# A change to a kernel

A Trainium2 kernel in Tile. Each change is traced through the code before it is run; then its result is given, and at the end why.

## The inputs

From the reference program:

~~~python
D_MODEL = 1024
BATCH = 1
SEQ = 256
DEPTH = 1
DEC_BATCH = 1
DEC_SEQ = 1024
PAST_LEN = 128
N_GROUPS = 4
D_POOL = D_MODEL
D_CONV = D_MODEL
D_FNET = D_MODEL
G_POOL = D_POOL // N_GROUPS
G_FNET = D_FNET // N_GROUPS
POOL_WINDOWS = (2, 4, 8, 16)
CONV_WIDTH = 31
CONV_PAD = CONV_WIDTH // 2
D_FF = 4 * D_MODEL
D_PLE = 256
N_BRANCH = 3
D_IN = D_POOL + 2 * D_CONV + D_FNET + N_BRANCH * D_MODEL
SPLITS = (D_POOL, D_POOL + 2 * D_CONV, D_POOL + 2 * D_CONV + D_FNET)
EPS = 1e-6
kernel_name = "hybrid_pool_conv_fourier_encoder"
_first_inputs = setup_inputs
_narrow_inputs = setup_inputs
~~~

The reference program's inputs, by name, type and shape:

~~~text
x_prompt: float32 [1, 256, 1024]
x_sample: float32 [1, 1024, 1024]
p_prompt: float32 [1, 1, 256, 256]
p_sample: float32 [1, 1, 1024, 256]
norm_mix_g: float32 [1, 1024]
w_in: float32 [1, 1024, 7168]
b_gate: float32 [1, 3072]
pool_w: float32 [1, 4, 256, 256]
pool_scale: float32 [1, 1024]
conv_w: float32 [1, 31, 1024]
conv_b: float32 [1, 1024]
conv_ln_g: float32 [1, 1024]
conv_ln_b: float32 [1, 1024]
conv_out_w: float32 [1, 1024, 1024]
fnet_w: float32 [1, 4, 256, 256]
w_o: float32 [1, 1024, 1024]
norm_ff_g: float32 [1, 1024]
w_ff1: float32 [1, 1024, 4096]
w_ff2: float32 [1, 4096, 1024]
norm_ple_g: float32 [1, 1024]
w_ple_gate: float32 [1, 1024, 1024]
w_ple_proj: float32 [1, 256, 1024]
final_norm_g: float32 [1024]
~~~

## The kernel

This version passes the check below. Parts that the changes do not touch are left out, as marked.

~~~python
from collections import deque
import numpy as np
import concourse.bass as bass
import concourse.tile as tile
from concourse import mybir
F32 = mybir.dt.float32
F32R = mybir.dt.float32r
AF = mybir.ActivationFunctionType
ALU = mybir.AluOpType
P = 128
KT = 8
S = 1024
R = 256
T = S + R
SLOT = 1288
WIDE = 1328
GAP = 15
TAPS = 31
CW = S + GAP + R
NB = ((0, 512), (512, 512), (1024, 256))
EW, OW = 642, 638
EPS = 1e-6
V_GMIX, V_GFF, V_GPLE, V_GFIN, V_BG, V_PS, V_CB, V_LG, V_LB, V_CWT = 0, 8, 16, 24, 32, 56, 64, 72, 80, 88
NV = V_CWT + KT * TAPS
NEDGE = 4 * 40
NCONST = NV + P + 10 + 1 + 4 + NEDGE
class Weights:
    def __init__(self, nc, pool, units):
        self.nc, self.pool, self.units = nc, pool, units
        self.raw, self.split = {}, {}
        self.loaded = self.prepared = self.at = 0
    def load(self, upto, parts=1):
        todo = []
        while self.loaded < min(upto, len(self.units)):
            i = self.loaded
            if self.units[i][1] is not None:
                self.raw[i] = self.pool.tile([P, 1024], F32, tag="wr", bufs=2, name=f"wr{i}")
# ... lines 38 to 46 left out
    def load_into(self, tiles):
        for t in tiles:
            self.nc.sync.dma_start(out=t[:, :1024], in_=self.units[self.loaded][1])
            self.raw[self.loaded] = t[:, :1024]
            self.loaded += 1
    def prepare_parts(self, parts):
        raw = self.raw.pop(self.prepared)
        hi, lo = self.operands()
        for c in range(0, 1024, 1024 // parts):
            cols = slice(c, c + 1024 // parts)
            self.nc.vector.tensor_copy(out=hi[:, cols], in_=raw[:, cols])
            self.nc.vector.tensor_tensor(out=lo[:, cols], in0=raw[:, cols], in1=hi[:, cols].bitcast(F32),
                                         op=ALU.subtract)
            yield
    def operands(self):
        i = self.prepared
        self.prepared += 1
        self.split[i] = tuple(self.pool.tile([P, 1024], F32R, tag=t, bufs=3, name=f"{t}{i}") for t in ("wh", "wl"))
        return self.split[i]
    def prepare(self, upto):
        nc = self.nc
        while self.prepared < min(upto, len(self.units)):
# ... lines 69 to 77 left out
            (nc.gpsimd if eng in "pq" else nc.vector).tensor_tensor(
                out=lo, in0=raw, in1=hi[:, :].bitcast(F32), op=ALU.subtract)
    def next(self, ahead=2, loads=3):
        i = self.at
        self.at += 1
        self.prepare(i + 1 + ahead)
        self.load(i + loads + ahead)
        return self.split.pop(i)
def trunk_tile(tc, nc, a):
    from contextlib import ExitStack
    with ExitStack() as ctx:
        _trunk(ctx, tc, nc, a)
def _trunk(ctx, tc, nc, a):
    cp = ctx.enter_context(tc.tile_pool(name="const", bufs=1))
    wp = ctx.enter_context(tc.tile_pool(name="wts", bufs=2))
    bp = ctx.enter_context(tc.tile_pool(name="big", bufs=1))
    dp = ctx.enter_context(tc.tile_pool(name="spill", bufs=1, space=bass.MemoryType.DRAM))
    pm = ctx.enter_context(tc.tile_pool(name="pm", bufs=2, space=bass.MemoryType.PSUM))
    pq = ctx.enter_context(tc.tile_pool(name="pq", bufs=2, space=bass.MemoryType.PSUM))
    ctx.enter_context(tc.manual_schedule(engines={mybir.EngineType.SP}))
    dve, act, pe, pool, sp = nc.vector, nc.scalar, nc.tensor, nc.gpsimd, nc.sync
    BUFS = dict(R=16, F=8, v=2, c=2, q=2, s=3)
    count = [0]
    def slot(tag, dt=F32, name="x"):
        count[0] += 1
        cols = WIDE if tag in "vc" else SLOT
        return bp.tile([P, cols], dt, tag=tag, bufs=BUFS[tag], name=f"{name}{count[0]}")
    def spill(cols, name):
        count[0] += 1
        return dp.tile([P, cols], F32, tag=f"{name}{count[0]}", name=f"d_{name}{count[0]}")
    def mm_psum():
        count[0] += 1
        return pm.tile([P, 1536], F32, tag="mm", name=f"mm{count[0]}")
    def sm_psum():
        count[0] += 1
        return pq.tile([P, 512], F32, tag="sm", name=f"sm{count[0]}")
    def f32(ap):
        return ap.bitcast(F32)
    cst = cp.tile([P, NCONST], F32, name="cst")
# ... lines 117 to 123 left out
    last_scale = cst[:, o:o + 4].rearrange("p (i s) -> p i s", i=2)
    o += 4
    edge = cst[:, o:o + NEDGE]
    mean_col = cp.tile([P, 1], F32, name="mean_col")
    dve.memset(mean_col, 1.0 / 1024.0)
    def vec(base, i):
        return cst[:, base + i:base + i + 1]
    bg = deque()
    def pump(budget):
        while bg and budget > 0:
            try:
                budget -= next(bg[0])
            except StopIteration:
                bg.popleft()
    def drain():
        pump(1e9)
    def passes(ps, w, x, wc, xo, blocks, first, last, between=None):
        (wh, wl), (xh, xl) = w, x
        for n, (ww, xx) in enumerate(((wh, xh), (wh, xl), (wl, xh))):
            for po, xb, size in blocks:
                ins = pe.matmul(ps[:, po:po + size], ww[:, wc:wc + P], xx[:, xo + xb:xo + xb + size],
                                start=first and n == 0, stop=last and n == 2)
                if between:
                    next(between, None)
        return ins
    TB = tuple((b, b, n) for b, n in NB)
    def mtile(ps, w, xs, wcs, blocks=TB, xo=0, first=True, last=True):
        for j, (x, wc) in enumerate(zip(xs, wcs)):
            passes(ps, w, x, wc, xo, blocks, first and j == 0, last and j == len(xs) - 1)
    def split(src, tag, name, cols=T, lo_tag=None, eng=dve):
        hi = slot(tag, dt=F32R, name=name + "h")
        lo = slot(lo_tag or tag, dt=F32R, name=name + "l")
        act.activation(out=hi[:, :cols], in_=src[:, :cols], func=AF.Copy)
        eng.tensor_tensor(out=lo[:, :cols], in0=src[:, :cols], in1=f32(hi[:, :cols]), op=ALU.subtract)
        return hi, lo
    def token_rsqrt(ss, lo=0, hi=T):
        n = (hi - lo) // P
        pc = sm_psum()
        for _ in token_sums(pc, ss, lo, hi):
            pass
        return rsqrt_of(pc, n)
    def token_sums(pc, ss, lo=0, hi=T):
        for j in range((hi - lo) // P):
            pe.matmul(pc[:, j:j + 1], ss[:, lo + j * P:lo + (j + 1) * P], ones_col, start=True, stop=True)
            yield
    def rsqrt_of(pc, n):
        count[0] += 1
        c = cp.tile([P, 10], F32, tag="cmp", bufs=2, name=f"cmp{count[0]}")
        r = cp.tile([P, 10], F32, tag="cmr", bufs=2, name=f"cmr{count[0]}")
        dve.tensor_scalar(out=c[:, :n], in0=pc[:, :n], scalar1=1.0 / 1024.0, scalar2=EPS,
                          op0=ALU.mult, op1=ALU.add)
        pool.tensor_tensor(out=r[:, :n], in0=c[:, :n], in1=mhalf[:, :n], op=ALU.pow)
        return r
    def token_rows(r, dst, lo=0, hi=T, by_dma=True):
        n = (hi - lo) // P
        if by_dma:
# ... lines 180 to 182 left out
            rt = cp.tile([10, P], F32, tag="cmt", bufs=1, name=f"cmt{count[0]}")
            act.activation(out=rt[:n, :], in_=ps[:n, :P], func=AF.Copy)
            d = dp.tile([1, T], F32, tag=f"rt{count[0]}", name=f"d_rt{count[0]}")
# ... lines 186 to 195 left out
    def token_stat(ss, dst, by_dma=True):
        token_rows(token_rsqrt(ss), dst, by_dma=by_dma)
    def stat_steps(ss, dst, k0, k1):
        r = []
        return {k0: lambda: r.append(token_rsqrt(ss)), k1: lambda: token_rows(r[0], dst)}
# ... lines 201 to 222 left out
    def row_tile(name):
        count[0] += 1
        return cp.tile([P, T], F32, tag="rb", bufs=1, name=f"{name}_{count[0]}")
    W = Weights(nc, wp, units)
    K8 = [k * P for k in range(KT)]
    def pool_raw(b, tag):
        t = slot(tag, name="wpr")
        sp.dma_start(out=t[:, :1024], in_=a["w_pool"][b])
        return t
    PARTS = (slice(0, 512), slice(512, T)), (slice(0, T),)
# ... lines 233 to 243 left out
    F = []
# ... lines 245 to 253 left out
    ph, mw_t, mw_d, X = [], [], [], []
    ss = slot("c", name="ss")
    def square(k):
        if k == 0:
            act.activation(out=ss[:, :T], in_=F[k][:, :T], func=AF.Square)
        else:
            sq = slot("v", name="sq")
            if k == 1:
                pool.tensor_tensor(out=sq[:, :T], in0=F[k][:, :T], in1=F[k][:, :T], op=ALU.mult)
            else:
                act.activation(out=sq[:, :T], in_=F[k][:, :T], func=AF.Square)
            dve.tensor_tensor(out=ss[:, :T], in0=ss[:, :T], in1=sq[:, :T], op=ALU.add)
    def proj(ps, w, i, k, between=None):
        passes(ps, w, ph[k], k * 512 + (i % 4) * P, 0, TB, k == 0, k == 1, between)
    prj = {}
    def proj_out(i, ps):
        st = slot("R" if i < 5 else "s", name="prj")
        act.activation(out=st[:, :T], in_=ps[:, :T], func=AF.Copy)
        prj[i] = st
    def proj_spill(i):
        sp.dma_start(out=proj_d[:, i * T:(i + 1) * T], in_=prj.pop(i)[:, :T])
# ... lines 275 to 287 left out
    def channel_map_out(g, pm_, ps_):
        t = slot("cv"[g % 2], dt=F32R, name="mw")
        for src, h, l, n in ((pm_[:, :512], t[:, :512], t[:, 512:1024], 512),
                             (ps_[:4], mid[0][:4, g * 256:(g + 1) * 256], mid[1][:4, g * 256:(g + 1) * 256], 256)):
            act.activation(out=h, in_=src, func=AF.Copy)
            dve.tensor_tensor(out=l, in0=src, in1=f32(h), op=ALU.subtract)
        mw_t.append(t)
    def xn_scale(k):
        dve.scalar_tensor_tensor(out=F[k][:, :T], in0=F[k][:, :T], scalar=vec(V_GMIX, k), in1=rb,
                                 op0=ALU.mult, op1=ALU.mult)
    def pool_slots():
        return slot("R", dt=F32R, name="wph"), slot("R", dt=F32R, name="wpl")
    def pool_split(raw, hi, lo):
        dve.tensor_copy(out=hi[:, :1024], in_=raw[:, :1024])
        dve.tensor_tensor(out=lo[:, :1024], in0=raw[:, :1024], in1=f32(hi[:, :1024]), op=ALU.subtract)
    first_u = []
    def fold_step(g, h, eng=act):
        w, m = W.next(0, 1), wp[g // 2]
        ps = mm_psum()
# ... lines 307 to 332 left out
    def map_step(g, w):
        return g, *channel_map(g, w, sm_psum(), sm_psum()[:, :256])
    xnh = []
    def xn_hi(k):
        hi = slot("R", dt=F32R, name="xnh")
        xnh.append(hi)
        return act.activation(out=hi[:, :T], in_=F[k][:, :T], func=AF.Copy)
    def xn_lo(k, eng=dve):
        lo = slot("R", dt=F32R, name="xnl")
        ins = eng.tensor_tensor(out=lo[:, :T], in0=F[k][:, :T], in1=f32(xnh[k][:, :T]), op=ALU.subtract)
        X.append((xnh[k], lo))
        return ins
    E = mybir.EngineType
    with tc.manual_schedule(engines={E.PE, E.DVE, E.Activation, E.Pool}):
# ... lines 347 to 354 left out
        for _ in steps:
            pass
        ct = slot("R", dt=F32R, name="ct")
# ... lines 358 to 361 left out
        pss = [mm_psum(), mm_psum()]
        for k, blocks, inner in ((0, TB[:1], 1), (0, TB[1:], 1), (1, TB, 0)):
# ... lines 364 to 367 left out
            for j, n in order:
                ww, xx = ((wh, xh), (wl, xh), (wh, xl))[j]
                wc = k * 512 + n * P
                for po, xb, size in blocks:
                    pe.matmul(pss[n][:, po:po + size], ww[:, wc:wc + P], xx[:, xb:xb + size],
                              start=k == 0 and j == 0, stop=k == 1 and j == 2)
        square(0)
        square(1)
        proj_out(0, pss[0])
        square(2)
        pool.dma_start(out=ct[:, :1156], in_=a["dft"][4][:, :1156])
        proj_out(1, pss[1])
        square(3)
        W.load_into(raws)
        def proj_tile(i):
            ps = mm_psum()
            proj(ps, w, i, 0)
            proj(ps, w, i, 1)
            return ps
# ... lines 387 to 389 left out
        proj_out(3, proj_tile(3))
        w = W.next(0, 0)
        ps = proj_tile(4)
        square(6)
# ... lines 394 to 404 left out
        ps = mm_psum()
# ... lines 406 to 408 left out
        ps = mm_psum()
# ... lines 410 to 420 left out
        mid = [slot("q", dt=F32R, name="mid") for _ in range(2)]
        wf = W.next(0, 1)
        channel_map_out(*map_step(0, wf))
        fold_step(0, 0)
# ... lines 425 to 432 left out
        xn_scale(0)
        wf = W.next(0, 1)
        channel_map_out(*map_step(2, wf))
        xn_hi(0)
# ... lines 437 to 465 left out
        xn_scale(6)
        xn_lo(5, pool)
        xn_hi(6)
        xn_lo(6)
# ... lines 470 to 472 left out
        for t in mw_t:
            mw_d.append(spill(1024, "mw"))
            sp.dma_start(out=mw_d[-1], in_=f32(t[:, :1024]))
        wu = [W.next(0, 3), W.next(0, 3)]
        pss_u = [mm_psum(), mm_psum()]
        for k in range(10):
            for n in range(2):
                j = k - 2 * n
                if 0 <= j < KT:
                    passes(pss_u[n], wu[n], X[j], K8[j], 0, TB, j == 0, j == KT - 1)
    msp_d = dp.tile([16, 1024], F32, tag="msp", name="d_msp")
    for n, t in enumerate((mid[0], mid[1], mid[0], mid[0])):
        act.dma_start(out=msp_d[4 * n:4 * n + 4, :], in_=f32(t[:4, :1024]))
    def fold(k):
        x = F[k]
        t = slot("s", name="fold")
        act.activation(out=t[:, 0:513:512], in_=x[:, 0:513:512], func=AF.Copy)
        dve.tensor_tensor(out=t[:, 1:512], in0=x[:, 1:512], in1=x[:, 1023:512:-1], op=ALU.add)
        yield .62
        dve.tensor_tensor(out=t[:, 513:1024], in0=x[:, 1:512], in1=x[:, 1023:512:-1], op=ALU.subtract)
        yield .62
        dve.tensor_tensor(out=x[:, 513:640], in0=x[:, 1025:1152], in1=x[:, 1279:1152:-1], op=ALU.add)
        dve.tensor_tensor(out=x[:, 642:769], in0=x[:, 1025:1152], in1=x[:, 1279:1152:-1], op=ALU.subtract)
        act.activation(out=x[:, 512:642:129], in_=x[:, 1024:1153:128], func=AF.Copy)
        act.activation(out=x[:, 640:641], in_=t[:, 256:257], func=AF.Copy)
        yield .4
        dve.tensor_tensor(out=x[:, 0:256], in0=t[:, 0:256], in1=t[:, 512:256:-1], op=ALU.add)
        dve.tensor_tensor(out=x[:, 256:512], in0=t[:, 0:256], in1=t[:, 512:256:-1], op=ALU.subtract)
        yield .67
        dve.tensor_tensor(out=x[:, 769:1024], in0=t[:, 513:768], in1=t[:, 1023:768:-1], op=ALU.subtract)
        dve.tensor_tensor(out=x[:, 1024:1280], in0=t[:, 513:769], in1=t[:, 1023:767:-1], op=ALU.add)
        yield .67
    pooled_d = [None] * 8
    def pooled(i, u):
        win = 1 + i // 2
        e = edge[:, (win - 1) * 40:win * 40]
        s, lo, hi = u, 0, 1304
        bufs = [slot("c", name="w1"), slot("c", name="w2")]
# ... lines 511 to 521 left out
        for c0, c1, e0 in ((8, 16, 0), (1024, 1048, 8), (1288, 1296, 32)):
            dve.tensor_tensor(out=s[:, c0:c1], in0=s[:, c0:c1], in1=e[:, e0:e0 + c1 - c0], op=ALU.mult)
        r = bufs[win % 2]
        for c0, n, o0 in ((8, S, 0), (1040, R, S)):
            dve.scalar_tensor_tensor(out=r[:, o0:o0 + n], in0=s[:, c0:c0 + n], scalar=1.0 / (1 << win),
                                     in1=u[:, c0:c0 + n], op0=ALU.mult, op1=ALU.subtract)
        pooled_d[i] = spill(T, "pl")
        act.dma_start(out=pooled_d[i], in_=r[:, :T])
        yield 1.8
    def pair(xs, blocks=TB, between=()):
        between = dict(between)
        ws = [W.next(), W.next(1)]
        pss = [mm_psum(), mm_psum()]
        for k in range(len(xs) + 2):
            for n in range(2):
                j = k - 2 * n
                if 0 <= j < len(xs):
                    ins = passes(pss[n], ws[n], xs[j], K8[j], 0, blocks, j == 0, j == len(xs) - 1)
            if k in between:
                with tc.issue_after(ins.ins):
                    between[k]()
        return pss
    inside = {}
    def single():
        w = W.next()
        ps = mm_psum()
        for j in range(KT):
            ins = passes(ps, w, X[j], K8[j], 0, TB, j == 0, j == KT - 1)
            if j in inside:
                with tc.issue_after(ins.ins):
                    inside.pop(j)()
        return ps
    def up_evac(i, ps):
        u = slot("v", name="up")
        for c0, c1 in ((0, 8), (1032, 1040), (1296, 1304)):
            pool.memset(u[:, c0:c1], 0.0)
        act.activation(out=u[:, 8:1032], in_=ps[:, :S], func=AF.Copy)
        act.activation(out=u[:, 1040:1296], in_=ps[:, S:T], func=AF.Copy)
        return u
    gate_d = []
    def gate(i):
        ps = single()
        st = slot("s", name="gt")
        act.activation(out=st[:, :T], in_=ps[:, :T], func=AF.Sigmoid, bias=vec(V_BG, i))
        d = spill(T, "gate")
        act.dma_start(out=d, in_=st[:, :T])
        gate_d.append(d)
    Z = []
    def zsplit(k):
        Z.append(split(F[k], "svcqFFFF"[k], "z", lo_tag="svcqFFFs"[k]))
        yield 1.4
    def fold_weights(g):
        p, m = slot("s", name="wf"), slot("s", name="wf")
        act.dma_start(out=p[:, :1024], in_=w_in[16 + 2 * g])
        act.dma_start(out=m[:, :1024], in_=w_in[17 + 2 * g])
        t = row_tile("wf")
        dve.tensor_tensor(out=t[:, :1024], in0=p[:, :1024], in1=m[:, :1024], op=ALU.add)
        yield 1.14
        dve.tensor_tensor(out=m[:, :1024], in0=p[:, :1024], in1=m[:, :1024], op=ALU.subtract)
        act.dma_start(out=folded[g], in_=t[:, :1024])
        act.dma_start(out=folded[4 + g], in_=m[:, :1024])
        yield 1.14
    fold_q = [fold(k) for k in range(KT)]
    for i, ps in enumerate(pss_u):
        bg.append(pooled(7 - i, up_evac(i, ps)))
        bg.append(fold_q.pop(0))
    with tc.issue_after(last[0].ins), tc.issue_after(last[1].ins):
        pump(12)
    for i in range(2, 8):
        ps = single()
        u = up_evac(i, ps)
        bg.append(pooled(7 - i, u))
        bg.append(fold_q.pop(0))
        if i < 6:
            bg.append(fold_weights(i - 2))
        with tc.issue_after(last[0].ins), tc.issue_after(last[1].ins):
            pump(13)
    bg.extend(zsplit(k) for k in range(KT - 1))
    for i in range(2):
        gate(i)
        pump(13)
    bg.append(zsplit(KT - 1))
    drain()
    EB = ((0, 0, 322), (512, 322, 320))
    OB = ((0, 0, 320), (512, 320, 318))
    u_d = {}
    def u_evac(key, ps, blocks, cols):
        st = slot("F", dt=F32R, name="u")
        for po, xo, n in blocks:
            act.activation(out=st[:, xo:xo + n], in_=ps[:, po:po + n], func=AF.Copy)
            dve.tensor_tensor(out=st[:, cols + xo:cols + xo + n], in0=ps[:, po:po + n],
                              in1=f32(st[:, xo:xo + n]), op=ALU.subtract)
        if key == ("e", "sp"):
            d = dp.tile([16, EW], F32, tag="usp", name="d_usp")
            for r, (r0, c0) in enumerate(((0, 0), (0, 0), (0, cols), (4, 0))):
                act.dma_start(out=d[4 * r:4 * r + 4, :], in_=f32(st[r0:r0 + 4, c0:c0 + cols]))
        else:
# ... lines 619 to 621 left out
    for g in range(4):
        w = W.next()
        ps = mm_psum()
        mtile(ps, w, Z, K8, EB)
        u_evac(("e", g), ps, EB, EW)
    wh, wl = W.next()
    dve.tensor_copy(out=wh.rearrange("p (k j) -> p k j", k=KT)[:, :, 4:8],
                    in_=f32(wl.rearrange("p (k j) -> p k j", k=KT)[:, :, 0:4]))
    ps = mm_psum()
    for k in range(KT):
        for n in range(2):
            for po, xb, size in EB:
                pe.matmul(ps[:, po:po + size], wh[:, K8[k]:K8[k] + P], Z[k][n][:, xb:xb + size],
                          start=k == 0 and n == 0, stop=k == KT - 1 and n == 1)
    u_evac(("e", "sp"), ps, EB, EW)
    for g in range(4):
        w = W.next()
        ps = mm_psum()
        mtile(ps, w, Z, K8, OB, xo=EW)
        u_evac(("o", g), ps, OB, OW)
    C = [None] * 8
    lsum = []
    def conv(i, v):
        acc = [slot("c", name="acc") for _ in range(2)]
        wt = lambda tap: vec(V_CWT, i * TAPS + tap)
        dve.tensor_scalar(out=acc[0][:, :CW], in0=v[:, 0:CW], scalar1=wt(0), scalar2=vec(V_CB, i),
                          op0=ALU.mult, op1=ALU.add)
        yield .9
        dve.tensor_scalar(out=acc[1][:, :CW], in0=v[:, 1:1 + CW], scalar1=wt(1), scalar2=None, op0=ALU.mult)
        yield .9
        for tap in range(2, TAPS):
            d = acc[tap % 2]
            dve.scalar_tensor_tensor(out=d[:, :CW], in0=v[:, tap:tap + CW], scalar=wt(tap), in1=d[:, :CW],
                                     op0=ALU.mult, op1=ALU.add)
            yield 1.48
        c = slot("F", name="vc")
# ... lines 658 to 661 left out
        if i == 0:
            t = slot("q", name="lsum")
            lsum.append(t)
            act.activation(out=t[:, :T], in_=c[:, :T], func=AF.Copy)
        else:
            t = lsum[0]
            dve.tensor_tensor(out=t[:, :T], in0=t[:, :T], in1=c[:, :T], op=ALU.add)
        yield 1.4
    SW, waiting, free = [], deque(), []
    def swish_splits():
        while free and waiting:
            SW.append(split(C[waiting.popleft()], "R", "sw"))
            yield 1.4
    def layernorm():
        t = lsum[0]
        mu = slot("v", name="mu")
        def mean():
            for b, n in NB:
                ps = sm_psum()
                pe.matmul(ps[:, :n], mean_col.to_broadcast([P, P]), t[:, b:b + n], start=True, stop=True)
                act.activation(out=mu[:, b:b + n], in_=ps[:, :n], func=AF.Copy)
        inside[6] = mean
        yield 1e9
        ss = slot("v", name="lss")
        for i in range(8):
            c = C[i]
            dve.tensor_tensor(out=c[:, :T], in0=c[:, :T], in1=mu[:, :T], op=ALU.subtract)
            yield 1.4
            if i == 0:
                act.activation(out=ss[:, :T], in_=c[:, :T], func=AF.Square)
            else:
# ... lines 693 to 695 left out
                yield 1.4
        rb = row_tile("rb")
        inside.update(stat_steps(ss, rb, 2, 6))
        yield 1e9
        yield 1e9
        for i in range(8):
            c = C[i]
            dve.tensor_tensor(out=c[:, :T], in0=c[:, :T], in1=rb, op=ALU.mult)
            yield 1.4
            sg = slot("c", name="sw")
            act.activation(out=c[:, :T], in_=c[:, :T], func=AF.Identity, scale=vec(V_LG, i), bias=vec(V_LB, i))
            act.activation(out=sg[:, :T], in_=c[:, :T], func=AF.Sigmoid)
            dve.tensor_tensor(out=c[:, :T], in0=c[:, :T], in1=sg[:, :T], op=ALU.mult)
            yield 1.4
            waiting.append(i)
            yield from swish_splits()
    for i in range(8):
        pg = single()
        sg = slot("s", name="sg")
        act.activation(out=sg[:, :T], in_=pg[:, :T], func=AF.Sigmoid)
        pump(13.5)
        pa = single()
        v = slot("v", name="vp")
        for c0 in (0, GAP + S, GAP + S + GAP + R):
            pool.memset(v[:, c0:c0 + GAP], 0.0)
        dve.tensor_tensor(out=v[:, GAP:GAP + S], in0=pa[:, :S], in1=sg[:, :S], op=ALU.mult)
        dve.tensor_tensor(out=v[:, 2 * GAP + S:2 * GAP + T], in0=pa[:, S:T], in1=sg[:, S:T], op=ALU.mult)
        bg.append(conv(i, v))
        pump(12)
# ... lines 725 to 727 left out
    bg.append(layernorm())
    for i in range(16, 24):
        gate(i)
        if i == 23:
            free.append(True)
            bg.appendleft(swish_splits())
        pump(13.5)
    drain()
    def reload(d, tag="s", name="rl", cols=T, dt=F32):
        t = slot(tag, dt=dt, name=name)
        (pool if dt == F32R else sp).dma_start(out=t[:, :cols], in_=d)
        return t
    X = SW
    M = [None] * 8
    D = [None] * 4
    def dft_load(i, tag):
        D[i] = slot(tag, dt=F32R, name="dft")
        pool.dma_start(out=D[i], in_=a["dft"][i])
    def contribute(m, gt, product):
        if M[m] is None:
            M[m] = slot("F", name="m")
            product(M[m])
        else:
            product(gt)
            dve.tensor_tensor(out=M[m][:, :T], in0=M[m][:, :T], in1=gt[:, :T], op=ALU.add)
    def conv_out(m, ps, gt):
        contribute(m, gt, lambda d: dve.tensor_tensor(
            out=d[:, :T], in0=ps[:, :T], in1=gt[:, :T], op=ALU.mult))
    def pool_out(m, r, gt):
        contribute(m, gt, lambda d: dve.scalar_tensor_tensor(
            out=d[:, :T], in0=r[:, :T], scalar=vec(V_PS, m), in1=gt[:, :T], op0=ALU.mult, op1=ALU.mult))
    MW, UP = {}, {}
    def m_load(g):
        t = MW[g] = slot("v", dt=F32R, name="mw")
        pool.dma_start(out=t[:, :1024], in_=mw_d[g])
        pool.dma_start(out=t[:16, 1024:1280], in_=msp_d[:, g * 256:(g + 1) * 256])
    def u_load(par, g):
        UP[(par, g)] = reload(u_d[(par, g)], "c", "u" + par, 2 * (EW if par == "e" else OW), F32R)
    def usp_load():
        nonlocal usp
        usp = slot("R", dt=F32R, name="usp")
        pool.dma_start(out=usp[:16, :EW], in_=u_d[("e", "sp")])
    usp = None
    PAIRS = ((("e", 0), ("e", 128)), (("e", 256), ("e", 384)), (("e", 512), ("o", 0)),
             (("o", 127), ("o", 254)), (("o", 382), ("o", 510)))
    evac = []
    def channel_dft(g, loc):
        ue, uo = UP.pop(("e", g)), UP.pop(("o", g))
        mw = MW.pop(g)
        for j, pair in enumerate(PAIRS):
            ps = sm_psum()
            t = slot("R", dt=F32R, name="pp")
            for q, (par, c0) in enumerate(pair):
                out = ps[:, q * 256:(q + 1) * 256]
                u, width, mo = (ue, EW, 0) if par == "e" else (uo, OW, 256)
                for z, (uu, mm) in enumerate(((0, mo), (0, 512 + mo), (width, mo))):
                    pe.matmul(out, u[:, uu + c0:uu + c0 + P], mw[:, mm:mm + 256],
                              start=z == 0, stop=par == "o" and z == 2)
                if par == "e":
                    pe.matmul(out, usp[:16, c0:c0 + P], mw[:16, 1024:1280], start=False, stop=True)
                loc[(par, c0)] = ((t, q * 256), (t, 512 + q * 256))
            act.activation(out=t[:, :512], in_=ps[:, :512], func=AF.Copy)
            evac.append(dve.tensor_tensor(out=t[:, 512:1024], in0=ps[:, :512], in1=f32(t[:, :512]), op=ALU.subtract))
            if j == 2:
                ps = sm_psum()
                count[0] += 1
                last = loc["last"] = cp.tile([P, 8], F32, tag="last", bufs=2, name=f"last{count[0]}")
                for ct in range(2):
                    out = ps[:, 2 * ct:2 * ct + 2]
                    for z, (uu, mm) in enumerate(((0, 0), (0, 512), (EW, 0))):
                        pe.matmul(out, mw[:, mm + ct * P:mm + (ct + 1) * P], ue[:, uu + EW - 2:uu + EW],
                                  start=z == 0, stop=False)
                    pe.matmul(out, mw[:16, 1024 + ct * P:1024 + (ct + 1) * P], usp[:16, EW - 2:EW],
                              start=False, stop=True)
                for ct in range(2):
                    evac.append(dve.tensor_tensor(
                        out=last[:, 4 * ct:4 * ct + 4].rearrange("p (i s) -> p i s", i=2),
                        in0=ps[:, 2 * ct:2 * ct + 2, None].to_broadcast([P, 2, 2]), in1=last_scale, op=ALU.mult))
                if g < 3:
                    u_load("e", g + 1)
            if j == 4 and g < 3:
                u_load("o", g + 1)
            yield
    gated = []
    def gate_add(keep=0):
        while len(gated) > keep:
            m, y, gt = gated.pop(0)
            if m > 4:
                dve.tensor_tensor(out=y[:, :T], in0=y[:, :T], in1=gt[:, :T], op=ALU.mult)
            dve.tensor_tensor(out=M[m][:, :T], in0=M[m][:, :T], in1=y[:, :T], op=ALU.add)
    def position_dft(g, loc):
        for ct in range(2):
            m = 2 * g + ct
            gt = reload(gate_d[16 + m])
            ps = mm_psum()
            def tab(i, o0, n):
                return D[i][:, o0:o0 + n], D[i + 1][:, o0:o0 + n]
            def terms(out, *ts):
                for j, (key, (hi, lo)) in enumerate(ts):
                    (th, oh), (tl, ol) = loc[key]
                    for n, (t, off, c) in enumerate(((th, oh, hi), (tl, ol, hi), (th, oh, lo))):
                        pe.matmul(out, t[:, off + ct * P:off + (ct + 1) * P], c,
                                  start=j == 0 and n == 0, stop=j == len(ts) - 1 and n == 2)
            terms(ps[:, 0:258], (("e", 0), tab(0, 0, 258)), (("e", 128), tab(0, 258, 258)))
            yield
            terms(ps[:, 1024:1280], (("e", 256), tab(2, 0, 256)), (("e", 384), tab(2, 256, 256)))
            yield
            terms(ps[:, 512:768], (("o", 127), tab(0, 516, 256)), (("o", 254), tab(0, 772, 256)))
            yield
            terms(ps[:, 768:1024], (("o", 382), tab(2, 512, 256)), (("o", 510), tab(2, 768, 256)))
            yield
            terms(ps[:, 1280:1536], (("e", 512), tab(2, 1024, 256)), (("o", 0), tab(0, 1028, 256)))
            bs = slot("s", name="bs")
            act.activation(out=bs[:, :512], in_=ps[:, 512:1024], func=AF.Copy)
            y = slot("q", name="y")
            add = [loc["last"][:, 4 * ct + n:4 * ct + n + 1] for n in range(4)]
            for e in range(2):
                dve.scalar_tensor_tensor(out=y[:, 2 * e:512:4], in0=ps[:, e:256:2], scalar=add[e],
                                         in1=bs[:, e:256:2], op0=ALU.add, op1=ALU.subtract)
                dve.scalar_tensor_tensor(out=y[:, 1020 + 2 * e:512:-4], in0=ps[:, 2 - e:256:2], scalar=add[e],
                                         in1=bs[:, 2 - e:256:2], op0=ALU.add, op1=ALU.add)
            act.activation(out=y[:, 512:513], in_=ps[:, 256:257], func=AF.Identity, bias=add[0])
            dve.tensor_tensor(out=y[:, 1:512:2], in0=ps[:, 1024:1280], in1=bs[:, 256:512], op=ALU.subtract)
            evac.append(dve.tensor_tensor(out=y[:, 1023:512:-2], in0=ps[:, 1024:1280], in1=bs[:, 256:512],
                                          op=ALU.add))
            for e in range(2):
                act.activation(out=y[:, S + e:T:2], in_=ps[:, 1280 + e:1536:2], func=AF.Identity, bias=add[2 + e])
            if m < 5:
                pool.tensor_tensor(out=y[:, :T], in0=y[:, :T], in1=gt[:, :T], op=ALU.mult)
            gated.append((m, y, gt))
            yield
    steps = [("conv", 0), ("conv", 1)] + [("pool", 0), ("pool", 1)]
    steps += [s for m in range(2, 5) for s in (("conv", m), ("pool", 2 * m - 2), ("pool", 2 * m - 1))]
    steps += [("conv", m) for m in range(5, 8)]
    def step_load(kind, m):
        if kind == "conv":
            return reload(gate_d[8 + m], "s", "gt")
        return reload(pooled_d[m], "vc"[m % 2], "pl"), reload(gate_d[m], "q", "gt")
    loc = [{} for _ in range(4)]
    ahead = deque(step_load(*s) for s in steps[:2])
    for n, (kind, m) in enumerate(steps):
        if n + 2 < len(steps):
            ahead.append(step_load(*steps[n + 2]))
        now = ahead.popleft()
        if kind == "pool":
            pool_out(m, *now)
            continue
        if m == 5:
            m_load(0)
            m_load(1)
            u_load("e", 0)
            u_load("o", 0)
        if m == 7:
            first = channel_dft(0, loc[0])
            inside.update({0: lambda: (usp_load(), dft_load(0, "R")),
                           1: lambda: dft_load(1, "R"),
                           2: lambda: (dft_load(2, "R"), dft_load(3, "R"))})
            inside.update({k: lambda: next(first) for k in range(4, KT)})
        if m == 0:
            pss = pair(X)
        conv_out(m, pss[m] if m < 2 else single(), now)
    X = []
    with tc.manual_schedule(engines={mybir.EngineType.PE}):
        next(first)
        for _ in first:
            pass
        for g in range(4):
            pos = position_dft(g, loc[g])
            if g < 3:
                chan = channel_dft(g + 1, loc[g + 1])
                for n, c in enumerate("PPPPPCPCPCPCPCP"):
                    next(pos if c == "P" else chan)
                    if n in (7, 13):
                        with tc.issue_after(evac[-1].ins):
                            gate_add(int(n == 7))
                for _ in chan:
                    pass
            if g < 2:
                m_load(g + 2)
            if g == 3:
                X += [split(M[k], "R", "mg", eng=pool) for k in range(3)]
            for n, _ in enumerate(pos):
                if g == 3 and n == 4:
                    gate_add()
    X += [split(M[k], "R", "mg", eng=pool if k == 3 else dve) for k in range(3, 5)]
    gate_add()
    X += [split(M[k], "R", "mg") for k in range(5, KT)]
    H = [None] * 8
    ss = None
    def square_sum(i, ss, h, lo=0, hi=T, tag="v", sq_tag="q"):
        if ss is None:
            ss = slot(tag, name="hss")
            act.activation(out=ss[:, lo:hi], in_=h[:, lo:hi], func=AF.Square)
        else:
            sq = slot(sq_tag, name="hsq")
            act.activation(out=sq[:, lo:hi], in_=h[:, lo:hi], func=AF.Square)
            dve.tensor_tensor(out=ss[:, lo:hi], in0=ss[:, lo:hi], in1=sq[:, lo:hi], op=ALU.add)
        return ss
    def scaled_split(h, g, name):
        hi = slot("R", dt=F32R, name=name + "h")
        lo = slot("R", dt=F32R, name=name + "l")
        act.activation(out=hi[:, :T], in_=h[:, :T], func=AF.Copy, scale=g)
        dve.scalar_tensor_tensor(out=lo[:, :T], in0=h[:, :T], scalar=g, in1=f32(hi[:, :T]),
                                 op0=ALU.mult, op1=ALU.subtract)
        return hi, lo
    def h_evac(i, ps):
        nonlocal ss
        x = reload(a["xT"][i])
        H[i] = slot("F", name="h")
        dve.tensor_tensor(out=H[i][:, :T], in0=ps[:, :T], in1=x[:, :T], op=ALU.add)
        ss = square_sum(i, ss, H[i])
    for i, ps in enumerate(pair(X)):
        h_evac(i, ps)
    for i in range(2, 8):
        h_evac(i, single())
    X = [scaled_split(H[k], vec(V_GFF, k), "hn") for k in range(KT)]
    rb = row_tile("rb")
    stat = stat_steps(ss, rb, 2, 4)
    ss = None
    XP = []
    for j in range(8):
        hid = []
        pss = pair(X, between=stat) if j == 0 else []
        for i in range(4):
            if j == 0 and i < 2:
                ps = pss[i]
            else:
                ps = single()
            t = slot("s", name="ff")
            dve.scalar_tensor_tensor(out=t[:, :T], in0=ps[:, :T], scalar=0.0, in1=rb, op0=ALU.max, op1=ALU.mult)
            act.activation(out=t[:, :T], in_=t[:, :T], func=AF.Square)
            hi = slot(("v", "v", "c", "c")[i], dt=F32R, name="hh")
            lo = slot(("q", "q", "s", "s")[i], dt=F32R, name="hl")
            act.activation(out=hi[:, :T], in_=t[:, :T], func=AF.Copy)
            dve.tensor_tensor(out=lo[:, :T], in0=t[:, :T], in1=f32(hi[:, :T]), op=ALU.subtract)
            hid.append((hi, lo))
        for q in range(4):
            w = W.next()
            pss2 = [mm_psum(), mm_psum()]
            for ks in ((0, 1), (2, 3)) if q == 0 else ((0, 1, 2, 3),):
                for n in range(2):
                    mtile(pss2[n], w, [hid[k] for k in ks], [k * 256 + n * P for k in ks],
                          first=ks[0] == 0, last=ks[-1] == 3)
            for n in range(2):
                h = H[2 * q + n]
# ... lines 973 to 978 left out
    kept = {}
    fs = None
    def first_gate(i, ps, pj):
        nonlocal fs
        t = slot("s", name="pg")
        for po, xo, m in TB[:2]:
            dve.tensor_tensor(out=t[:, xo:xo + m], in0=ps[:, po:po + m], in1=rb2[:, xo:xo + m], op=ALU.mult)
        act.activation(out=t[:, :S], in_=t[:, :S], func=AF.Sigmoid)
        yield
        dve.tensor_tensor(out=t[:, :S], in0=t[:, :S], in1=pj[:, :S], op=ALU.mult)
        dve.tensor_tensor(out=H[i][:, :S], in0=H[i][:, :S], in1=t[:, :S], op=ALU.add)
        yield
        sq = slot("q", name="hsq")
        act.activation(out=sq[:, :S], in_=H[i][:, :S], func=AF.Square)
        yield
        if fs is None:
            fs = sq
        else:
            dve.tensor_tensor(out=fs[:, :S], in0=fs[:, :S], in1=sq[:, :S], op=ALU.add)
    pss = pair(XP, TB[:2], stat)
    for i in range(8):
        pj = slot("s", name="pj")
        act.dma_start(out=pj[:, :S], in_=proj_d[:, i * T:i * T + S])
        if i < 2:
            ps = pss[i]
        else:
            w = W.next() if i < 7 else W.next(0, 4)
            if i > 4:
                kept[i] = w
# ... lines 1008 to 1010 left out
        if i < 7:
            for _ in steps:
                pass
        if i == 3:
            pj2 = [slot("c", name="pj") for _ in range(2)]
            for h in range(2):
                sp.dma_start(out=pj2[h][:, :4 * R].rearrange("p (k t) -> p k t", t=R),
                             in_=proj_d.rearrange("p (k t) -> p k t", t=T)[:, 4 * h:4 * h + 4, S:T])
    with tc.manual_schedule(engines={E.PE, E.DVE, E.Activation, E.Pool}):
        next(steps)
        wk = slot("v", name="wk")
        tk = slot("s", name="tk")
        order = (7, 6, 5, 0, 1, 2, 3, 4)
        fs2 = wk[:, :R]
        pss = {}
        def quarter(t, n):
            return t[:, (n % 4) * R:(n % 4 + 1) * R]
        def gate_a(n):
            t = quarter(tk, n)
            dve.tensor_tensor(out=t, in0=pss[n][:, :R], in1=rb2[:, S:T], op=ALU.mult)
            act.activation(out=t, in_=t, func=AF.Sigmoid)
        def gate_b(n):
            i = order[n]
            t = quarter(tk, n)
            h = H[i][:, S:T]
            dve.tensor_tensor(out=t, in0=t, in1=quarter(pj2[i // 4], i), op=ALU.mult)
            dve.tensor_tensor(out=h, in0=h, in1=t, op=ALU.add)
        def gate_c(n, eng, between=lambda: None):
            i = order[n]
            h = H[i][:, S:T]
            sq = wk[:, (1 + n % 4) * R:(2 + n % 4) * R] if n else fs2
            act.activation(out=sq, in_=h, func=AF.Square)
            between()
            if n:
                eng.tensor_tensor(out=fs2, in0=fs2, in1=sq, op=ALU.add)
            act.activation(out=quarter(hy[i // 4], i), in_=h, func=AF.Copy, scale=vec(V_GFIN, i))
        def out_first(i, eng):
            y = H[i][:, :S]
            if eng is dve:
                dve.scalar_tensor_tensor(out=y, in0=y, scalar=vec(V_GFIN, i), in1=rb[:, :S],
                                         op0=ALU.mult, op1=ALU.mult)
            else:
                eng.tensor_tensor(out=y, in0=y, in1=rb[:, :S], op=ALU.mult)
            sp.dma_start(out=a["yT"][i][:, :S], in_=y)
        by_dve = {4: (0, 1), 5: (2,), 6: (3,)}
        by_pool = {4: (4,), 7: (5,)}
        base = W.at
        for n, i in enumerate(order):
            w = kept[i] if i in kept else W.next(0, 1)
            if n == 3:
                r = token_rsqrt(fs, 0, S)
                W.prepare(base + 3)
            if n == 4:
                hy = [slot("q", name="hy") for _ in range(2)]
                token_rows(r, rb, 0, S, by_dma=False)
            pss[n] = mm_psum()
            mtile(pss[n], w, XP, K8, ((0, S, R),))
            if n > 1:
                gate_b(n - 2)
            for m in {4: (0, 1)}.get(n, (n - 3,) if n > 4 else ()):
                gate_c(m, pool)
            for k in by_dve.get(n, ()):
                out_first(k, dve)
            if n < 2:
                next(steps)
            if n == 7:
                gate_b(6)
# ... lines 1078 to 1081 left out
            if n == 1:
                next(steps, None)
            if n == 0:
                W.load_into([slot("s", name="wr") for _ in range(2)])
            for k in by_pool.get(n, ()):
                out_first(k, pool)
            if n != 2:
                W.prepare(base + n + 1)
            if 0 < n < 3:
                k = 3 + n
                act.activation(out=H[k][:, :S], in_=H[k][:, :S], func=AF.Copy, scale=vec(V_GFIN, k))
        gate_b(7)
        gate_c(7, dve)
# ... lines 1095 to 1097 left out
        token_rows(r, rb, S, T, by_dma=False)
        for q in (2, 3, 0, 1):
            y = hy[q // 2][:, (q % 2) * 2 * R:(q % 2 + 1) * 2 * R].rearrange("p (k t) -> p k t", t=R)
            dve.tensor_tensor(out=y, in0=y, in1=rb[:, None, S:T].to_broadcast([P, 2, R]), op=ALU.mult)
            (sp, act)[q % 2].dma_start(out=a["yT"][2 * q:2 * q + 2, :, S:T].rearrange("k p t -> p k t"), in_=y)
def _round12(x):
    m, e = np.frexp(x.astype(np.float32).astype(np.float64))
    return np.ldexp(np.round(m * 4096.0) / 4096.0, e).astype(np.float32)
def _dft_tables():
    t = np.zeros((5, P, SLOT), np.float64)
    s = np.arange(P)[:, None].astype(np.float64)
    pi = np.pi
    def put(i, o, v):
        t[i, :, o:o + v.shape[1]] = v
    e = np.arange(258)[None, :]
    d = np.arange(256)[None, :]
    odd = 2 * d + 1
    for h in range(2):
# ... lines 1116 to 1130 left out
    put(0, 1028, b)
    c = np.arange(P)[None, :]
    for k in range(2):
        put(4, k * P, np.cos(2 * pi * (((s + 128 * k) * c) % 256) / 256))
# ... lines 1135 to 1147 left out
        def factor(size, t):
            cnt = min(t + h - 1, size - 1) - max(t - h, 0) + 1
            return win / cnt
# ... lines 1151 to 1156 left out
def _layout(i):
    f = np.float32
    def unit(w, m):
        return w.reshape(KT, P, m, P).transpose(2, 1, 0, 3).reshape(m, P, KT * P)
    out = {}
    out["xT"] = np.ascontiguousarray(np.concatenate([i["x_sample"][0], i["x_prompt"][0]], 0).T).reshape(KT, P, T)
    out["pT"] = np.ascontiguousarray(np.concatenate([i["p_sample"][0, 0], i["p_prompt"][0, 0]], 0).T).reshape(2, P, T)
    w = i["w_in"][0]
# ... lines 1165 to 1184 left out
    def cols_of(v, n):
        return v.reshape(n, P).T
    cst = [cols_of(i[n], m) for n, m in (
        ("norm_mix_g", 8), ("norm_ff_g", 8), ("norm_ple_g", 8), ("final_norm_g", 8), ("b_gate", 24),
        ("pool_scale", 8), ("conv_b", 8), ("conv_ln_g", 8), ("conv_ln_b", 8))]
    cst.append(i["conv_w"][0].reshape(TAPS, KT, P).transpose(2, 1, 0).reshape(P, KT * TAPS))
    cst += [np.eye(P, dtype=f), np.full((P, 10), -0.5, f), np.ones((P, 1), f),
            np.broadcast_to(np.array([1 / 512, -1 / 512, 1 / 256, -1 / 256], f), (P, 4)),
# ... lines 1193 to 1196 left out
def kernel(**inputs):
    import concourse.bacc as bacc
    from concourse.bass_utils import run_bass_kernel_spmd
    arrays = _layout({k: np.asarray(v) for k, v in inputs.items()})
    nc = bacc.Bacc("TRN2", target_bir_lowering=False, num_devices=1)
    aps = {k: nc.dram_tensor(f"in_{k}", v.shape, F32, kind="ExternalInput").ap() for k, v in arrays.items()}
    aps["yT"] = nc.dram_tensor("out_yT", (KT, P, T), F32, kind="ExternalOutput").ap()
    with tile.TileContext(nc) as tc:
        trunk_tile(tc, nc, aps)
    res = run_bass_kernel_spmd(nc, [{f"in_{k}": v for k, v in arrays.items()}], core_ids=[0])
    y = res.results[0]["out_yT"].reshape(1024, T)
    return (np.ascontiguousarray(y[:, S:].T).reshape(1, R, 1024), np.ascontiguousarray(y[:, :S].T).reshape(1, S, 1024))
~~~

## The check

Each version is built for the chip and then run in the instruction-level simulator with its race detector on. The run must end, and the outputs must be finite and agree with the reference within bounds. A version can fail by a data race, a semaphore race, a deadlock, NaN or inf, wrong values, a read of memory that it has not written, or a refusal by the build. The simulator fills memory that was never written with NaN and refuses most reads of bytes that still belong to an earlier tile. Tile gives a tile its slot at its first write; tiles of one tag take their slots in the order in which the code first writes them, while other ready work may be reordered; a deadlock over slots is found when the kernel is built.

## Change 1, to the kernel above

~~~diff
--- before.py
+++ after.py
@@ -770,7 +770,6 @@
     usp = None
     PAIRS = ((("e", 0), ("e", 128)), (("e", 256), ("e", 384)), (("e", 512), ("o", 0)),
              (("o", 127), ("o", 254)), (("o", 382), ("o", 510)))
-    evac = []
     def channel_dft(g, loc):
         ue, uo = UP.pop(("e", g)), UP.pop(("o", g))
         mw = MW.pop(g)
@@ -787,7 +786,7 @@
                     pe.matmul(out, usp[:16, c0:c0 + P], mw[:16, 1024:1280], start=False, stop=True)
                 loc[(par, c0)] = ((t, q * 256), (t, 512 + q * 256))
             act.activation(out=t[:, :512], in_=ps[:, :512], func=AF.Copy)
-            evac.append(dve.tensor_tensor(out=t[:, 512:1024], in0=ps[:, :512], in1=f32(t[:, :512]), op=ALU.subtract))
+            dve.tensor_tensor(out=t[:, 512:1024], in0=ps[:, :512], in1=f32(t[:, :512]), op=ALU.subtract)
             if j == 2:
                 ps = sm_psum()
                 count[0] += 1
@@ -800,21 +799,20 @@
                     pe.matmul(out, mw[:16, 1024 + ct * P:1024 + (ct + 1) * P], usp[:16, EW - 2:EW],
                               start=False, stop=True)
                 for ct in range(2):
-                    evac.append(dve.tensor_tensor(
+                    dve.tensor_tensor(
                         out=last[:, 4 * ct:4 * ct + 4].rearrange("p (i s) -> p i s", i=2),
-                        in0=ps[:, 2 * ct:2 * ct + 2, None].to_broadcast([P, 2, 2]), in1=last_scale, op=ALU.mult))
+                        in0=ps[:, 2 * ct:2 * ct + 2, None].to_broadcast([P, 2, 2]), in1=last_scale, op=ALU.mult)
                 if g < 3:
                     u_load("e", g + 1)
             if j == 4 and g < 3:
                 u_load("o", g + 1)
             yield
     gated = []
-    def gate_add(keep=0):
-        while len(gated) > keep:
-            m, y, gt = gated.pop(0)
-            if m > 4:
-                dve.tensor_tensor(out=y[:, :T], in0=y[:, :T], in1=gt[:, :T], op=ALU.mult)
-            dve.tensor_tensor(out=M[m][:, :T], in0=M[m][:, :T], in1=y[:, :T], op=ALU.add)
+    def gate_add():
+        m, y, gt = gated.pop(0)
+        if m > 5:
+            dve.tensor_tensor(out=y[:, :T], in0=y[:, :T], in1=gt[:, :T], op=ALU.mult)
+        dve.tensor_tensor(out=M[m][:, :T], in0=M[m][:, :T], in1=y[:, :T], op=ALU.add)
     def position_dft(g, loc):
         for ct in range(2):
             m = 2 * g + ct
@@ -837,22 +835,21 @@
             terms(ps[:, 768:1024], (("o", 382), tab(2, 512, 256)), (("o", 510), tab(2, 768, 256)))
             yield
             terms(ps[:, 1280:1536], (("e", 512), tab(2, 1024, 256)), (("o", 0), tab(0, 1028, 256)))
-            bs = slot("s", name="bs")
-            act.activation(out=bs[:, :512], in_=ps[:, 512:1024], func=AF.Copy)
-            y = slot("q", name="y")
+            b = [bs[:, 512 * ct:512 * ct + 256], bs[:, 512 * ct + 256:512 * ct + 512]]
+            act.activation(out=bs[:, 512 * ct:512 * ct + 512], in_=ps[:, 512:1024], func=AF.Copy)
+            y = slot("s" if m == 7 else "q", name="y")
             add = [loc["last"][:, 4 * ct + n:4 * ct + n + 1] for n in range(4)]
             for e in range(2):
                 dve.scalar_tensor_tensor(out=y[:, 2 * e:512:4], in0=ps[:, e:256:2], scalar=add[e],
-                                         in1=bs[:, e:256:2], op0=ALU.add, op1=ALU.subtract)
+                                         in1=b[0][:, e::2], op0=ALU.add, op1=ALU.subtract)
                 dve.scalar_tensor_tensor(out=y[:, 1020 + 2 * e:512:-4], in0=ps[:, 2 - e:256:2], scalar=add[e],
-                                         in1=bs[:, 2 - e:256:2], op0=ALU.add, op1=ALU.add)
-            act.activation(out=y[:, 512:513], in_=ps[:, 256:257], func=AF.Identity, bias=add[0])
-            dve.tensor_tensor(out=y[:, 1:512:2], in0=ps[:, 1024:1280], in1=bs[:, 256:512], op=ALU.subtract)
-            evac.append(dve.tensor_tensor(out=y[:, 1023:512:-2], in0=ps[:, 1024:1280], in1=bs[:, 256:512],
-                                          op=ALU.add))
+                                         in1=b[0][:, 2 - e::2], op0=ALU.add, op1=ALU.add)
             for e in range(2):
                 act.activation(out=y[:, S + e:T:2], in_=ps[:, 1280 + e:1536:2], func=AF.Identity, bias=add[2 + e])
-            if m < 5:
+            act.activation(out=y[:, 512:513], in_=ps[:, 256:257], func=AF.Identity, bias=add[0])
+            dve.tensor_tensor(out=y[:, 1:512:2], in0=ps[:, 1024:1280], in1=b[1], op=ALU.subtract)
+            dve.tensor_tensor(out=y[:, 1023:512:-2], in0=ps[:, 1024:1280], in1=b[1], op=ALU.add)
+            if m < 6:
                 pool.tensor_tensor(out=y[:, :T], in0=y[:, :T], in1=gt[:, :T], op=ALU.mult)
             gated.append((m, y, gt))
             yield
@@ -885,33 +882,38 @@
             inside.update({k: lambda: next(first) for k in range(4, KT)})
         if m == 0:
             pss = pair(X)
-        conv_out(m, pss[m] if m < 2 else single(), now)
+        ps = pss[m] if m < 2 else single()
+        if m < 7:
+            conv_out(m, ps, now)
     X = []
-    with tc.manual_schedule(engines={mybir.EngineType.PE}):
-        next(first)
+    bs = row_tile("bs")
+    with tc.manual_schedule(engines={E.PE, E.DVE, E.Activation, E.Pool}):
         for _ in first:
             pass
+        conv_out(7, ps, now)
         for g in range(4):
             pos = position_dft(g, loc[g])
-            if g < 3:
-                chan = channel_dft(g + 1, loc[g + 1])
-                for n, c in enumerate("PPPPPCPCPCPCPCP"):
-                    next(pos if c == "P" else chan)
-                    if n in (7, 13):
-                        with tc.issue_after(evac[-1].ins):
-                            gate_add(int(n == 7))
-                for _ in chan:
-                    pass
+            if g == 3:
+                break
+            chan = channel_dft(g + 1, loc[g + 1])
+            for n, c in enumerate("PPPPPCPCPCPCPCP"):
+                next(pos if c == "P" else chan)
+                if n == 11 and g > 0:
+                    gate_add()
+            for _ in chan:
+                pass
             if g < 2:
                 m_load(g + 2)
-            if g == 3:
-                X += [split(M[k], "R", "mg", eng=pool) for k in range(3)]
-            for n, _ in enumerate(pos):
-                if g == 3 and n == 4:
-                    gate_add()
-    X += [split(M[k], "R", "mg", eng=pool if k == 3 else dve) for k in range(3, 5)]
-    gate_add()
-    X += [split(M[k], "R", "mg") for k in range(5, KT)]
+            gate_add()
+        X += [split(M[k], "R", "mg", eng=(pool, dve, pool)[k]) for k in range(2)]
+        for n in range(5):
+            next(pos)
+        X += [split(M[2], "R", "mg", eng=pool)]
+        for _ in pos:
+            pass
+        while gated:
+            gate_add()
+    X += [split(M[k], "R", "mg") for k in range(3, KT)]
     H = [None] * 8
     ss = None
     def square_sum(i, ss, h, lo=0, hi=T, tag="v", sq_tag="q"):
~~~

### Trace

1. Hunks in order.
 - `evac = []` goes; the three `evac.append(...)` wrappers in `channel_dft` and `position_dft` become bare DVE calls.
 - `gate_add` loses `keep`, handles one entry per call, and multiplies on DVE for `m > 5` instead of `m > 4`.
 - `position_dft`: `bs` is no longer a `"s"` slot but an outer tile, split by `ct` into columns 0:512 and 512:1024; `y` is tag `"q"` except m=7, which takes `"s"`; the ACT writes of `y` change places; the Pool multiply covers m < 6.
 - Steps loop: `conv_out(7, ...)` is skipped there and issued later.
 - DFT section: `bs = row_tile("bs")` (pool `cp`, tag `"rb"`, bufs=1); the manual region widens from PE to PE, DVE, Activation and Pool; `gate_add` calls, `break` at g=3 and the places of the splits change.

2. Names. `E = mybir.EngineType` stands in `_trunk` before the first manual region, so `E.PE` resolves. `position_dft` no longer assigns `bs`, so it closes over `bs = row_tile("bs")`, assigned before the first `next(pos)`. `b` is local. No printed line still uses `evac` or `keep`. `ps` and `now` at `conv_out(7, ps, now)` are those of the last step, because `steps` ends with `("conv", 7)`; `channel_dft` has its own local `ps`.

3. Index check of the new `bs` views. `b[0]` is 256 columns. For e=0, `b[0][:, 0::2]` has 128 elements, against `ps[:, 0:256:2]` with 128 and `y[:, 0:512:4]` with 128. Its partner `b[0][:, 2::2]` has 127, `ps[:, 2:256:2]` 127, and `y[:, 1020:512:-4]` runs 1020 to 516, also 127. For e=1: 128, 128 and `y[:, 1022:512:-4]` 1022 to 514, 128. `b[1]` is 256 columns, like `ps[:, 1024:1280]` and the odd columns of `y`. Slicing a slice has a precedent in `e[:, e0:e0 + c1 - c0]` of `pooled`. `y` coverage: evens 0–510, 512 by ACT, 514–1022, odds 1–511 and 513–1023, then `S + e:T:2`. Every column 0:1280 is written before the multiply by `gt`.

4. Who writes `bs` before each read? `act.activation(out=bs[:, 512 * ct:512 * ct + 512], in_=ps[:, 512:1024], ...)` fills exactly the two 256-column views read after it. Columns 1024:1280 are never read. On the next g, ACT overwrites the half of the same `ct`; its DVE readers are earlier in the code, and Tile tracks that write-after-read dependency.

5. The slot of `bs`. Could tag `"rb"` with bufs=1 be held? The earlier holders are the first `rb` (read by `xn_scale`), the `wf` row tiles of `fold_weights` and layernorm's `rb`; the last printed layernorm read is `dve.tensor_tensor(... in1=rb ...)`, generated at the latest in the `drain()` that precedes `reload`. The next holder, `rb = row_tile("rb")` after the H loop, is written first in `stat_steps`, after all reads of `bs`. The slot is free on both sides, and no SBUF is added: tag and shape existed.

6. How often is each m gated? In `"PPPPPCPCPCPCPCP"` the P's sit at 0–4, 6, 8, 10, 12, 14. The generator appends to `gated` on its fifth and tenth `next`, so at n=4 and n=14.
 - g=0: y0 at n=4, y1 at n=14; the call at the end pops 0. Left: [1].
 - g=1: y2 at n=4; n=11 pops 1; y3 at n=14; the end pops 2. Left: [3].
 - g=2: y4; n=11 pops 3; y5; the end pops 4. Left: [5].
 - g=3: after five nexts y6; the rest gives y7; `while gated` pops 5, 6, 7.
 Each m is added once. Pool multiplies m=0..5 (`if m < 6`), DVE m=6,7 (`if m > 5`): one multiply each.

7. Tag `"q"`, bufs=2, under DVE program order: does any y wait for a release that comes later? y2 needs y0, popped at the end of g=0. y3 (n=14) needs y1, popped at n=11. y4 needs y2, popped at the end of g=1. y5 needs y3, popped at n=11 of g=2. y6 needs y4, popped at the end of g=2. y7 would have needed y5, still pending, but it is in `"s"`. Every release precedes its taker.

8. Tag `"s"`, bufs=3: conv gates 5, 6, 7, then gt0..gt7 and y7. gt2 needs conv gate 7, released by `conv_out(7)`, now before the loop over g. gt3 needs gt0 (Pool multiply at g=0). gt7 needs gt4 (Pool multiply at n=4 of g=2). At y7's first write gt6 and gt7 are live and gt5 went with the Pool multiply of m=5, so the third slot is free. The following xT reload needs one of gt6, gt7, y7, all released by `while gated`. SP's gt loads need nothing later on SP, since their spills were written in the gate phase.

9. Tag `"R"`, bufs=16. In g=0..2 the most is loc[g] 5 + loc[g+1] 5 + D 4 + usp 1 = 15. At g=3 usp and loc[2] are done: 5 + 4 = 9, plus four tiles for splits 0 and 1 makes 13, plus two for split 2 makes 15. Splits 3..7 take ten after loc[3] and D are finished: 6 + 10 = 16. It fits exactly, with all releases earlier in the code.

10. Pool's in-order queue now also carries `u_load`, `m_load`, gate multiplies and two splits. `u_load("e", g + 1)` at j=2 waits for ue(g), whose last reads, the `last` matmuls, stand above it. `u_load("o", g + 1)` at j=4 waits for uo(g), last read in that j. `m_load(g + 2)` waits for mw(g), read only in chan(g), finished earlier. chan(2) needs MW[2], loaded at the end of g=0; chan(3) MW[3], end of g=1. No wait points forward.

11. PSUM. conv 7's `mm` tile is held through the end of chan(0). pos(0) ct=0 takes the other buffer, released by `conv_out(6)`; ct=1 needs conv 7's, released by `conv_out(7)` before the loop. The `sm` tiles are evacuated in code order. M[7] already exists from ("pool", 7), so `contribute` multiplies into gt and adds. Within one `ps`, ACT's reads of 1280:1536 share bank 2 with DVE's 1024:1280, and column 256 shares bank 0 with DVE. The Trainium skill's PSUM page says two engines on one bank and quadrant collide, reads included; the order between them comes from Tile's bank-level dependencies, and both orders here are acyclic: DVE bank 0 before ACT column 256, ACT bank 2 before DVE bank 2.

12. Is any M split before it is final? Splits 0 and 1 follow gate_add 0 and 1; split 2 follows gate_add(2) at the end of g=1; splits 3..7 come after `while gated`. `(pool, dve, pool)[k]` is indexed by 0 and 1 only. The operands are SBUF, so Pool is legal.

13. Tag `"last"`, bufs=2: last(g+2) is written in chan(g+2) during iteration g+1, after pos(g) has read last(g). The removed `issue_after(evac[-1].ins)` added only a NoSync ordering edge; no data wait went with it. `load`, `prepare` and `token_rows` are partly left out; the diff does not edit them.

14. Weighing: the riskiest new access is y7 in `"s"` together with the two `"q"` buffers under four in-order engines. It closes with the n=11 `gate_add()` and `y = slot("s" if m == 7 else "q", name="y")`. Index lengths, gate counts and slot totals agree, and no fault was found. The remaining doubt is builder behaviour at the edges of the manual region. The forecast is that the version passes.

Verdict before the run: it passes the check (chance of passing: 90 in 100).

### Result

The version passed the check.

## Why change 1 passed

A near version deadlocked:

~~~text
DeadlockException: Deadlock detected!
Tile wh80_7638 (needed by I-7640, InstTensorCopy from kernel.py::75) is waiting for a slot of tag 'wh' of pool 'wts' (bufs=3); all of that tag's slots are held by wh77_6611, wh78_6692, wh79_7473.
Tile rl538_7631 (needed by I-7632, InstDMACopy from kernel.py::738) is waiting for a slot of tag 's' of pool 'big' (bufs=3); all of that tag's slots are held by rl515_7355, rl520_7403, rl535_7625.
Tile y522_7437 (needed by I-7438, InstTensorScalarPtr from kernel.py::843) is waiting for a slot of tag 'q' of pool 'big' (bufs=2); all of that tag's slots are held by y510_7335, y517_7389.
[cut]
~~~

From that version to this one:

~~~diff
--- before.py
+++ after.py
@@ -838,5 +838,5 @@
             b = [bs[:, 512 * ct:512 * ct + 256], bs[:, 512 * ct + 256:512 * ct + 512]]
             act.activation(out=bs[:, 512 * ct:512 * ct + 512], in_=ps[:, 512:1024], func=AF.Copy)
-            y = slot("q", name="y")
+            y = slot("s" if m == 7 else "q", name="y")
             add = [loc["last"][:, 4 * ct + n:4 * ct + n + 1] for n in range(4)]
             for e in range(2):
~~~

The riskiest place is the two slots of tag `"q"` (`q=2`) while DVE runs in program order inside `tc.manual_schedule(engines={E.PE, E.DVE, E.Activation, E.Pool})`. At g=3 y5 is still pending in `gated` and y6 has just joined it. Both are released only in `while gated: gate_add()`, after `for _ in pos`, and that loop is where y7 gets its first DVE write. With y7 in `"q"`, DVE must do that write before the adds that would free a slot.

The near version's message shows this. `y522_7437` waits for `'q'`, held by `y510_7335` and `y517_7389`; counting `count[0]` back, these are y7, y5 and y6. The waits of `rl538` and `wh80` follow: `rl538` needs an `"s"` slot, and gt6 and gt7 (`rl515`, `rl520`) can be freed only by the blocked DVE multiplies of `gate_add`; the third holder, `rl535`, is the xT reload of the first `h_evac`, whose add needs matmuls on splits that come after those gates.

`y = slot("s" if m == 7 else "q", name="y")` removes the wait. At y7's first write gt6 and gt7 are the only live `"s"` tiles, gt5 having ended with the Pool multiply of m=5 (`if m < 6`). The rule comes from the code and the message: a slot taker must not precede, on an in-order engine, the instruction that releases its slot.

In the kernel before the change the manual region opened there named only PE, which left DVE reorderable.

On a chip. No chip run of this version is shown, and a pass in the simulator leaves that open.

The trace in hindsight. Step 7 decided it: it named y5 as pending when y7 is taken, and step 8 found y7 a free `"s"` slot; the near version's message confirms both. The counts of steps 3, 6, 8 and 9 hold on recount. Step 2 slips in one detail: the first manual region is the SP one that `ctx.enter_context` opens at the head of `_trunk`, before `E` is assigned; `E` does stand before every use of `E.PE`, so its conclusion holds. Step 5 rests partly on `token_rows`, which is partly left out; the pass settles that for the simulator. The doubt in step 14, builder behaviour at the edges of the manual region, is settled by the build.

To carry over. When a change puts more engines under manual order, list for each tag the pending tiles at every first write, and check that a slot is free or that the instruction releasing one of them neither depends on that write nor stands behind it on an in-order engine, nor depends on work that stands behind it there.
